# A change to a kernel

A Trainium2 kernel in raw Bass. Each change is traced through the code before it is run; then its result is given, and at the end why.

## The inputs

From the reference program:

~~~python
D_MODEL = 1024
BATCH = 1
SEQ = 1024
DEPTH = 1
DEC_BATCH = 8
DEC_SEQ = 16
PAST_LEN = 512
CHUNK = 64
N_MEM = 256
FOX_HEAD_DIM = 64
FOX_HEADS = D_MODEL // 128
FOX_WIDTH = FOX_HEADS * FOX_HEAD_DIM
POOL_WINDOWS = (2, 4, 8, 16)
POOL_GROUPS = 4
POOL_WIDTH = D_MODEL // 2
POOL_GROUP_DIM = POOL_WIDTH // POOL_GROUPS
POOL_HIST = 15
MEM_HEADS = 4
MEM_WIDTH = D_MODEL // 2
MEM_HEAD_DIM = MEM_WIDTH // MEM_HEADS
N_BRANCH = 3
D_FF = 4 * D_MODEL
Q_BLOCK = 128
EPS = 1e-6
FORGET_BIAS = 2.0
SPLIT_SIZES = (FOX_WIDTH, FOX_WIDTH, FOX_WIDTH, FOX_HEADS, POOL_WIDTH, MEM_WIDTH, N_BRANCH * D_MODEL)
IN_DIM = 3 * FOX_WIDTH + FOX_HEADS + POOL_WIDTH + MEM_WIDTH + N_BRANCH * D_MODEL
kernel_name = 'fox_pool_memory_hybrid_stream_step'
_drawn_inputs = setup_inputs
def setup_inputs(seed: int = 0) -> dict:
    key = jax.random.key(seed)
    ks = jax.random.split(key, 24)
    def nrm(k, shape, scale=1.0):
        return scale * jax.random.normal(k, shape, jnp.float32)
    D = D_MODEL
    return {
        'x_prompt': nrm(ks[0], (BATCH, SEQ, D)),
        'x_sample': nrm(ks[1], (DEC_BATCH, DEC_SEQ, D)),
        'mem_prompt': nrm(ks[2], (BATCH, N_MEM, D)),
        'cache_fox_k': nrm(ks[3], (DEPTH, DEC_BATCH, PAST_LEN, FOX_HEADS, FOX_HEAD_DIM)),
        'cache_fox_v': nrm(ks[4], (DEPTH, DEC_BATCH, PAST_LEN, FOX_HEADS, FOX_HEAD_DIM)),
        'cache_fox_logf': jax.nn.log_sigmoid(FORGET_BIAS + nrm(ks[5], (DEPTH, DEC_BATCH, PAST_LEN, FOX_HEADS), 0.5)),
        'cache_pool': nrm(ks[6], (DEPTH, DEC_BATCH, POOL_HIST, POOL_WIDTH)),
        'cache_mem_k': nrm(ks[7], (DEPTH, DEC_BATCH, N_MEM, MEM_HEADS, MEM_HEAD_DIM)),
        'cache_mem_v': nrm(ks[8], (DEPTH, DEC_BATCH, N_MEM, MEM_HEADS, MEM_HEAD_DIM)),
        'g_attn': 1.0 + nrm(ks[9], (DEPTH, D), 0.1),
        'w_in': nrm(ks[10], (DEPTH, D, IN_DIM), D ** -0.5),
        'b_f': FORGET_BIAS + nrm(ks[11], (DEPTH, FOX_HEADS), 0.1),
        'w_pool': nrm(ks[12], (DEPTH, POOL_GROUPS, POOL_GROUP_DIM, POOL_GROUP_DIM), POOL_GROUP_DIM ** -0.5),
        's_pool': 1.0 + nrm(ks[13], (DEPTH, POOL_WIDTH), 0.1),
        'g_mem': 1.0 + nrm(ks[14], (DEPTH, D), 0.1),
        'w_mkv': nrm(ks[15], (DEPTH, D, 2 * MEM_WIDTH), D ** -0.5),
        'w_br_fox': nrm(ks[16], (DEPTH, FOX_WIDTH, D), FOX_WIDTH ** -0.5),
        'w_br_pool': nrm(ks[17], (DEPTH, POOL_WIDTH, D), POOL_WIDTH ** -0.5),
        'w_br_mem': nrm(ks[18], (DEPTH, MEM_WIDTH, D), MEM_WIDTH ** -0.5),
        'w_out': nrm(ks[19], (DEPTH, D, D), D ** -0.5),
        'g_mlp': 1.0 + nrm(ks[20], (DEPTH, D), 0.1),
        'w_up': nrm(ks[21], (DEPTH, D, D_FF), D ** -0.5),
        'w_down': nrm(ks[22], (DEPTH, D_FF, D), D_FF ** -0.5),
        'g_final': 1.0 + nrm(ks[23], (D,), 0.1),
    }
def setup_inputs(seed=0):
    import zlib
    import numpy as np
    out = dict(_drawn_inputs(seed))
    spreads = {}
    factors = {}
    for name, (base, spread) in spreads.items():
        noise = np.random.default_rng([zlib.crc32(name.encode()), seed]).standard_normal(out[name].shape)
        drawn = base * np.exp(spread * noise) if base else spread * noise
        out[name] = __import__('jax').numpy.asarray(drawn.astype(out[name].dtype))
    for name, factor in factors.items():
        out[name] = (out[name] * factor).astype(out[name].dtype)
    return out
~~~

## The kernel

This version passes the check below. Parts that the changes do not touch are left out, as marked.

~~~python
from contextlib import ExitStack
from dataclasses import dataclass
import concourse.bass as bass
from concourse import mybir
ALU = mybir.AluOpType
ACT = mybir.ActivationFunctionType
F32 = mybir.dt.float32
F32R = mybir.dt.float32r
AX_X = mybir.AxisListType.X
P = 128
BIG = 2.0 ** 127
EPS = 1e-6
COMBOS = ((0, 0), (0, 1), (1, 0))
# ... lines 14 to 23 left out
def encoder_program(nc, x_prompt, x_sample, mem_prompt, cache_fox_k, cache_fox_v, cache_fox_logf, cache_pool,
# ... lines 25 to 28 left out
    D = x_prompt.shape[2]
    SEQ = x_prompt.shape[1]
    NB, NQ = x_sample.shape[0], x_sample.shape[1]
    PAST = cache_fox_k.shape[2]
    FH, FD = cache_fox_k.shape[3], cache_fox_k.shape[4]
    MH, MD = cache_mem_k.shape[3], cache_mem_k.shape[4]
    NMEM = mem_prompt.shape[1]
# ... lines 36 to 39 left out
    KT = D // P
    BT = FW // P
    QT = SEQ // P
    NT = QT + 1
    T = NT * P
    TB = T // 3
    MT = NMEM // P
    ST = PAST // P
    FT = DFF // P
    CH = 4
    NCH = FT // CH
# ... lines 51 to 57 left out
    win, wmkv, wout, wup, wdown = rows(w_in), rows(w_mkv), rows(w_out), rows(w_up), rows(w_down)
# ... lines 59 to 76 left out
    plan = []
    weights = []
    def add(kind, i, j=0, src=None, kt=KT, blocks=3, halves=None, hi=0, c=-1):
        last = plan[-1] if plan else None
        b = last.b + last.blocks if last else 0
        e = last.e + splits[-1] if last else 0
        if src is not None:
            c = len(weights)
            weights.append((src, kt))
        plan.append(Step(kind, i, j, c, b, blocks, e, halves or (2 * blocks if kt == KT else blocks)))
        splits.append(hi)
# ... lines 88 to 93 left out
    for g, ns in enumerate(((0, 1, 2), (3, 4, 5), (6, 7))):
        for n in ns:
            add("memkv", n, src=wmkv[:, :, (n % 2) * MH * MD + (n // 2) * P:(n % 2) * MH * MD + (n // 2 + 1) * P],
                blocks=1, halves=1)
# ... lines 98 to 116 left out
    for h in range(MH):
        add("qm", h, src=win[:, :, C_QM + h * P:C_QM + (h + 1) * P])
    for m in (1, 2):
        for n in range(KT):
            merge_tile(m, n)
    for n in range(KT):
        add("out", n, src=wout[:, :, n * P:(n + 1) * P])
    for it in range(NCH + 1):
# ... lines 125 to 131 stand in the diff
    over = {s.c: s.b + s.blocks for s in plan if s.c >= 0}
    beside = {}
    def put(where, *what):
        beside.setdefault(where, []).append(what)
    for n, what in enumerate(("neg", "plus", "logf", "scan", "turn", "tok", "cs")):
        put(("memkv", n + 1, 0, 0), "forget", what)
    for g in range(BT):
        put(("u", g + 1, 0, 0) if g + 1 < BT else ("q", 0, 0, 0), "pool", g)
# ... lines 140 to 153 left out
    for s in range(BT * QT + 3):
        put(where[7 + s], "mem", s)
    put(where[7 + BT * QT + 2], "first", 1, 0)
    put(where[7 + BT * QT + 3], "first", 1, 1)
    for s in range(3 * NB + 1):
        put(where[7 + BT * QT + 4 + s], "sample", 1, s)
    for g in range(BT):
        put(("gate", 2, 0, 1 + g), "refill", 1, g)
# ... lines 162 to 167 stand in the diff
        ps = ctx.enter_context(nc.psum_tensor("ps", [P, 8, 512], F32))
        BASE = (nc.sbuf_base + 31) // 32 * 32
        SIZE = 229120
        ctx.enter_context(nc.sbuf_tensor("map", [P, SIZE // 4], F32))
        def tensor(name, shape, at, dt=F32):
            size = 4
            for n in shape[1:]:
                size *= n
            assert at % 32 == 0 and at + size <= SIZE, (name, at, size)
            return nc.alloc_sbuf_tensor_at(name, shape, dt, offset=BASE + at)
        def parts(name, shape, at):
            size = 4
            for n in shape[1:]:
                size *= n
            return [tensor(f"{name}_hi", shape, at, F32R), tensor(f"{name}_lo", shape, at + size, F32R)]
        A_AT, X_AT, W_AT = 0, 8 * KT * T, 8 * KT * T + 8 * BT * T
        C_AT = W_AT + 6 * 4 * KT * P
# ... lines 185 to 189 left out
        ident = tensor("ident", [P, P], C_AT)
# ... lines 191 to 194 left out
        eps_t = tensor("eps_t", [P, 1], C_AT + 1664)
# ... lines 196 to 199 left out
        MX, NM, SUM, RC = [[small[:, 4 * i + k:4 * i + k + 1] for k in range(4)] for i in range(4)]
        PAD = small[:, 16:17]
        ident_2 = tensor("ident_2", [P, FD], C_AT + 1920, F32R)
        R_AT = C_AT + 2176
# ... lines 204 to 210 left out
        ME = [tensor(f"memn_{x}", [P, KT, NMEM], X_AT + 4 * T * (2 + BT * n), F32R) for n, x in enumerate(("hi", "lo"))]
# ... lines 212 to 245 left out
        QS = parts("qs", [P, BT, P], R3_AT + 5120)
        KS = parts("ks", [P, BT, P], R3_AT + 9216)
        sf = dict(kraw=tensor("foxs_kraw", [P, ST, 512], R_AT), kt=parts("foxs_kt", [P, 4, ST * P + NQ], R_AT + 8192),
                  qpad=parts("foxs_qpad", [P, 4 * (P + 2 * NQ)], R_AT + 25088),
                  bias=tensor("foxs_bias", [P, PAST + NQ], R_AT + 30208), om=tensor("foxs_om", [P, 512], R_AT + 32768),
# ... lines 251 to 275 left out
        H = tensor("h", [P, KT, T], X_AT)
        E_AT = R_AT + 8 * KT * T
        xtok = [tensor(f"xtok{k}", [P, NT, P], E_AT + 4608 * k) for k in range(2)]
        acc = tensor("h_acc", [P, T], E_AT + 9216)
        sq = [tensor(f"h_sq{k}", [P, TB], E_AT + 13824 + 1536 * k) for k in range(2)]
        ones = tensor("ones", [P, P], E_AT + 16896)
        AC = [parts(f"ff{k}", [P, CH, T], R_AT + 8 * CH * T * k) for k in range(2)]
        rstd = tensor("rstd", [P, T], E_AT + 9216)
        ff_r = [tensor(f"ff_r{k}", [P, TB], E_AT + 1536 * k) for k in range(2)]
# ... lines 285 to 291 stand in the diff
        raw_full = [sem(f"raw_full{k}") for k in range(2)]
        w_hi = [sem(f"w_hi{k}") for k in range(2)]
        w_lo = [sem(f"w_lo{k}") for k in range(2)]
        blk_over = sem("blk_over")
        bank_free = [sem(f"bank_free{k}") for k in range(3)]
        ev_hi = sem("ev_hi")
        g_in = group("g", "attn", "mem", "fin")
        xi = [sem(f"x_in_full{k}") for k in range(4)]
        xn = group("xn", "squared", "rooted", "recip", "scaled", "turned", "hi", "done")
# ... lines 301 to 304 left out
        tok_full = sem("tok_full")
        tok_stored = [sem(f"tok_stored{k}") for k in range(2)]
        kst_stored = sem("kst_stored")
        at_s = group("at", "s_over", "s_read", "negmax", "exp", "recip", "p_ready", "t_over", "pt_hi", "pt_lo",
                     "pv_over", "o_low", "o_done", "negc_in", "o_stored", "max")
        sa = group("sample", "k_in", "v_in", "vn_in", "bias_in", "q_clear", "q_pad", "kt_over", "kt_hi", "kt_lo",
                   "s_over", "masked", "s_read", "negmax", "exp", "recip", "p_ready", "pt_over", "pt_hi", "pt_lo",
                   "v_hi", "v_lo", "pv_over", "om", "ot_over", "o_hi", "o_done", "block", "block_step", "max", "k_new")
        mg = group("merge", "added", "hi", "lo")
        prod_stored = [sem(f"prod_stored{k}") for k in range(2)]
# ... lines 315 to 325 stand in the diff
            eng.wait_ge(bank_free[b % 3], b // 3 + 1)
        def finished(eng, b):
            eng.wait_ge(blk_over, b + 1)
        def cols(j):
            return slice(j * TB, (j + 1) * TB)
        def tok_use(kind, i, j):
# ... lines 332 to 351 left out
        def split_hi(act, c):
# ... lines 353 to 356 left out
            if c >= 2:
                act.wait_ge(blk_over, over[c - 2])
            nc.scalar.activation(W[c % 2][0][:, 0:kt, :], w_raw[c % 2][:, 0:kt, :], ACT.Copy).then_inc(w_hi[c % 2], 1)
        def split_lo(dve, c):
# ... lines 361 to 364 left out
            nc.vector.tensor_tensor(W[c % 2][1][:, 0:kt, :], w_raw[c % 2][:, 0:kt, :],
                                    W[c % 2][0][:, 0:kt, :].bitcast(F32), ALU.subtract).then_inc(w_lo[c % 2], 1)
        UNITS, PAIRS = 16 * BT, 8 * BT
        M_UNITS, M_PAIRS = MH * QT, MH * QT // 2
        def col(group_of, u):
            return group_of[u % 4]
        def turned_tiles():
            return ps[:, 2:4, :].rearrange("p a (x q) -> p (a x) q", q=P)
        def pooled_view(u):
            return u[:, 16 + SEQ:UW].rearrange("p (b t) -> p b t", b=NB)
        def norm_tile(t):
            if t < NT:
                return A, slice(t * P, (t + 1) * P), g_x, (xp_rows[:, t, :] if t < QT else xs_rows)
# ... lines 378 to 383 stand in the diff
            new: bool
            tiles: int
            heads: int
            q: list
            base: int
            kd: object
# ... lines 390 to 398 left out
        def _(sp):
            def load_tile(t):
                if t >= 4:
                    sp.wait_ge(xn["scaled"], t - 3)
# ... lines 403 to 405 left out
            sp.dma_start(g_x[:], g_attn.rearrange("l d -> (l d)").partition_broadcast(P)).then_inc(g_in["attn"], 16)
            for t in range(2, 4):
                load_tile(t)
            sp.dma_start(g_m[:], g_mem.rearrange("l d -> (l d)").partition_broadcast(P)).then_inc(g_in["mem"], 16)
# ... lines 410 to 504 left out
            def mem(s):
# ... lines 506 to 513 left out
                if s == 18:
                    sp.wait_ge(me["lo"], 3)
# ... lines 516 to 523 left out
            def beside_sp(what, *args):
                if what == "forget":
                    forget(*args)
                elif what == "fox":
                    fox(*args)
                elif what == "first" and args[1] == 1:
                    load_keys(samples[args[0]], 1)
                elif what == "sample":
                    sample(*args)
                elif what == "mem_parts":
# ... lines 534 to 539 stand in the diff
                elif n == 1:
                    emptied(sp, at["br", 2, KT - 1].b + 2)
                cs = slice(n * P, (n + 1) * P)
                sp.dma_start(xtok[n % 2][:, 0:QT, :], xp_rows[:, :, cs]).then_inc(ou[f"xtok_in{n % 2}"], 16)
                sp.dma_start(xtok[n % 2][:, QT, :], xs_rows[:, cs]).then_inc(ou[f"xtok_in{n % 2}"], 16)
            for s in plan[FIRST:]:
                for x in range(s.halves):
# ... lines 547 to 560 left out
                    if s.kind == "gate" and s.i and x >= 3:
# ... lines 562 to 568 left out
                        sp.dma_start(prev[i % 3][:], merged[s.i - 1, s.j, :, cols(x - 3)]).then_inc(prev_in[i % 3], 16)
# ... lines 570 to 574 left out
                    if s.kind in ("memturn", "kturn", "vturn") or s.kind == "qm" and x % 2:
# ... lines 576 to 580 left out
                        if s.kind == "memturn":
                            cs = slice(s.i // 2 * P, (s.i // 2 + 1) * P)
                            sp.dma_start((mv_out if s.i % 2 else mk_out)[:, :, cs], buf[:, 0:MT, :]).then_inc(stored, 16)
                        elif s.kind == "qm":
                            sp.dma_start(mem_q[:, s.i, cols(j)], buf[:].rearrange("p t c -> p (t c)")).then_inc(stored, 16)
# ... lines 586 to 591 left out
                    if s.kind == "br" and s.i < 2:
                        i = 3 * s.j + x
                        if s.i == 0:
                            emptied(sp, s.b + x)
                        else:
                            sp.wait_ge(mg["added"], i + 1)
                        src = (prod1 if s.i else prod0)[i % 2]
                        sp.dma_start(merged[s.i, s.j, :, cols(x)], src[:]).then_inc(prod_stored[i % 2], 16)
                if s.kind == "mix" and s.i == 0:
                    sp.wait_ge(po["tail"], BT)
                    sp.dma_start(new_pool_p.rearrange("l a j c -> (l a j) c"),
                                 p_tail[P - HIST:P, 0, :]).then_inc(po["stored"], 16)
# ... lines 604 to 619 stand in the diff
            sp.wait_ge(po["stored"], 16 * (1 + NB))
        @block.gpsimd
        def _(pool):
            step = [0]
            def then_next(ins):
                step[0] += 1
                ins.then_inc(consts_step, 1)
                pool.wait_ge(consts_step, step[0])
            nc.gpsimd.memset(eps_t[:], EPS)
# ... lines 629 to 672 left out
        def _(pe):
# ... lines 674 to 724 left out
            def fox(p, s):
                n = 16 * p
                def scores(u):
# ... lines 728 to 731 left out
                    for lo in range(0, keys, 512):
                        hi = min(lo + 512, keys)
# ... lines 734 to 740 left out
                def values(u):
# ... lines 742 to 745 left out
                    blocks = u % QT + 1
                    for x in range(blocks):
                        lo = P if x == blocks - 1 else 0
# ... lines 749 to 783 left out
            def sample(k, s):
                a, (i, part) = samples[k], divmod(s, 3)
                c, b = a.base + i, a.b
                def scores():
# ... lines 788 to 805 left out
                    for j in range(4):
                        pe.wait_ge(sa["kt_lo"], 4 * c + j + 1)
                        for n, (x, y) in enumerate(COMBOS):
                            first, end = j == 0 and n == 0, j == 3 and n == 2
# ... lines 810 to 814 left out
                def values():
                    pe.wait_ge(sa["pt_lo"], c)
                    pe.wait_ge(sa["v_lo"], c)
                    for n, (x, y) in enumerate(COMBOS):
                        for t in range(a.tiles):
                            end = n == 2 and t == a.tiles - 1 and not a.new
# ... lines 821 to 900 left out
            def x_turn(n):
                pe.wait_ge(ou[f"xtok_in{n % 2}"], 32 * (n // 2 + 1))
                if n:
                    pe.wait_ge(ou["x"], n)
                for t in range(NT):
                    last = nc.tensor.transpose(ps[:, t // 3, t % 3 * P:(t % 3 + 1) * P], xtok[n % 2][:, t, :], ident[:])
                last.then_inc(ou["turned"], 1)
            def rstd_sums():
                pe.wait_ge(ou["acc"], 3 * (KT - 1))
                pe.wait_ge(ou["x"], KT)
                for j in range(3):
                    last = nc.tensor.matmul(ps[:, j, 0:TB], ones[:], acc[:, cols(j)], start=True, stop=True)
                last.then_inc(ou["summed"], 1)
            def beside_pe(what, *args):
# ... lines 915 to 918 left out
                elif what == "fox":
                    fox(*args)
                elif what == "first":
                    turn_keys(samples[args[0]], 0, args[1])
                elif what == "sample":
                    sample(*args)
                elif what == "mem":
                    mem(*args)
                elif what == "x_turn":
# ... lines 928 to 933 stand in the diff
                b, k = s.b + j, s.c % 2
                if x == 0:
                    pe.wait_ge(w_lo[k], s.c // 2 + 1)
                if part == 0:
                    emptied(pe, b - 3)
                for t in range(part * kt // per, (part + 1) * kt // per):
                    for n, (a, z) in enumerate(COMBOS):
                        last = nc.tensor.matmul(bank(b)[:, 0:width], W[k][a][:, t, :],
                                                moving[z][:, t, j * width:(j + 1) * width],
                                                start=(t == 0 and n == 0), stop=(t == kt - 1 and n == 2))
                if part == per - 1:
                    last.then_inc(blk_over, 1)
            def turned(s, x):
                b = s.b + x
                emptied(pe, b - 3)
                dst = bank(b)
# ... lines 950 to 969 left out
                last.then_inc(blk_over, 1)
            def mixed(s, x):
# ... lines 972 to 978 left out
                last.then_inc(blk_over, 1)
            for s in plan[FIRST:]:
                for x in range(s.halves):
# ... lines 982 to 990 left out
                    elif s.kind == "br":
# ... lines 992 to 994 left out
                        elif s.j == 0:
                            pe.wait_ge(xr["lo"], BT if s.i == 1 else 2 * BT + 1)
                            if s.i == 1:
                                pe.wait_ge(sa["o_done"], NB)
                        product(s, x, X, kt=BT)
                    elif s.kind == "out":
                        if s.i == 0:
                            pe.wait_ge(mg["lo"], 3 * (KT - 1) + j + 1)
                        product(s, x, M)
                    elif s.kind == "up":
# ... lines 1005 to 1024 stand in the diff
                act.wait_ge(xi[t % 4], 16 * (t // 4 + 1))
                nc.scalar.activation(x_sq[:], x_in[t % 4][:], ACT.Square, accum_out=col(SUM, t)).then_inc(xn["squared"], 1)
                act.wait_ge(xn["squared"], t + 1)
                nc.scalar.activation(col(RC, t), col(SUM, t), ACT.Sqrt, bias=eps_t[:],
                                     scale=1.0 / D).then_inc(xn["rooted"], 1)
            def turned_hi(t):
                act.wait_ge(xn["turned"], t + 1)
                dst, tokens, _, _ = norm_tile(t)
                nc.scalar.activation(dst[0][:, :, tokens], norm_banks(t), ACT.Copy).then_inc(xn["hi"], 1)
            def early(s):
# ... lines 1035 to 1037 left out
                if s.kind == "forget":
                    if s.j == 0:
                        act.wait_ge(fs["b_in"], 16)
                    nc.scalar.activation(f_x[:, cols(s.j)], src[0:FH, :], ACT.Identity, bias=f_b[:]).then_inc(free, 1)
                else:
                    pool_in(s.j, src).then_inc(free, 1)
            def pool_in(j, src):
# ... lines 1045 to 1048 left out
                if j == 2:
                    nc.scalar.activation(u_f[:, 0:P], src[:, LAST - P:LAST], ACT.Copy)
                    nc.scalar.activation(u_f[:, P:2 * P], src[:, LAST:TB], ACT.Copy).then_inc(po["u"], 1)
# ... lines 1052 to 1083 left out
            def exponent(u, src, dst, scale):
# ... lines 1085 to 1090 left out
                bias = col(MX if u < UNITS else NM, u)
                nc.scalar.activation(dst, src, ACT.Exp, bias=bias, scale=scale,
                                     accum_out=col(SUM, u)).then_inc(at_s["exp"], 1)
# ... lines 1094 to 1154 left out
            def sample(k, s):
# ... lines 1156 to 1166 left out
                if part == 0 and i < NB:
                    if a.new:
                        act.wait_ge(sa["s_read"], c + 1)
                        nc.scalar.activation(p, p, ACT.Exp, bias=col(MX, c), scale=-1.0,
                                             accum_out=col(SUM, c)).then_inc(sa["exp"], 1)
                    else:
# ... lines 1173 to 1175 left out
                        nc.scalar.activation(p, ps[:, 2, 0:a.tiles * P], ACT.Exp, bias=col(NM, c), scale=M_SCALE,
                                             accum_out=col(SUM, c)).then_inc(sa["exp"], 1)
                    act.wait_ge(sa["recip"], c + 1)
                    nc.scalar.activation(p, p, ACT.Copy, scale=col(RC, c)).then_inc(sa["p_ready"], 1)
# ... lines 1180 to 1202 left out
            def refill(k, g):
                if g == 0:
                    act.wait_ge(xr["in"], 16 * BT * (k + 1))
                nc.scalar.activation(X[0][:, g, 0:SEQ], x_raw[:, g, 0:SEQ], ACT.Copy).then_inc(xr["hi"], 1)
                if k and g == BT - 1:
                    act.wait_ge(sa["o_done"], 2 * NB)
                    nc.scalar.activation(X[0][:, :, SEQ:T], sm["os"][:], ACT.Copy).then_inc(xr["hi"], 1)
            def rstd_root():
                act.wait_ge(ou["summed"], 1)
# ... lines 1212 to 1217 stand in the diff
                elif what == "pool":
                    pool_hi(*args)
                elif what == "fox":
                    fox(*args)
                elif what == "first":
                    keys_hi(samples[args[0]], 0, args[1])
                elif what == "sample":
                    sample(*args)
                elif what == "refill":
                    refill(*args)
                elif what == "mem_parts":
                    mem_parts()
                elif what == "mem":
# ... lines 1231 to 1236 stand in the diff
                free = bank_free[b % 3]
                if s.kind == "out":
                    emptied(act, b)
                    nc.scalar.activation(A[0][:, s.i, cols(j)], H[:, s.i, cols(j)], ACT.Copy,
                                         scale=g_col[:, s.i:s.i + 1]).then_inc(ou["hg_hi"], 1)
                    if s.i == 0:
                        nc.scalar.activation(acc[:, cols(j)], H[:, 0, cols(j)], ACT.Square).then_inc(ou["sq"], 1)
                    else:
                        if 3 * s.i + j >= 5:
                            act.wait_ge(ou["acc"], 3 * s.i + j - 4)
                        nc.scalar.activation(sq[(3 * s.i + j) % 2][:], H[:, s.i, cols(j)],
                                             ACT.Square).then_inc(ou["sq"], 1)
                    return
                if s.kind == "up":
                    i = 3 * (CH * s.i + s.j) + j
                    emptied(act, b)
                    nc.scalar.activation(AC[s.i % 2][0][:, s.j, cols(j)], ff_r[i % 2][:], ACT.Square).then_inc(ff["hi"], 1)
                    return
                if s.kind == "br":
                    if s.i == 2:
                        i = 3 * s.j + j
# ... lines 1258 to 1264 stand in the diff
                    if s.i >= 2:
                        finished(act, at["memturn", s.i - 2, 0].b)
                        if s.i % 2 == 0:
                            act.wait_ge(kst_stored, 16 * (s.i // 2))
                    nc.scalar.activation(kst[s.i % 2][:], src[:, 0:NMEM], ACT.Copy).then_inc(free, 1)
                elif s.kind in ("memturn", "kturn"):
                    n = tok_use(s.kind, s.i, j)
# ... lines 1272 to 1274 left out
                    nc.scalar.activation(tok[n % 2][:, 0:w, :], src[:, 0:w * P].rearrange("p (t c) -> p t c", c=P),
                                         ACT.Copy).then_inc(tok_full, 1)
                    act.wait_ge(tok_full, n + 1)
                    act.sem_inc(free, 1)
                elif s.kind == "qm":
# ... lines 1280 to 1283 left out
                    nc.scalar.activation(tok_q[n % 2][:].rearrange("p t c -> p (t c)"), src,
                                         ACT.Copy).then_inc(tok_full, 1)
# ... lines 1286 to 1292 left out
                elif s.kind in ("q", "k"):
                    dst, rest, scale = (fq, QS, FD ** -0.5) if s.kind == "q" else (fk, KS, 1.0)
# ... lines 1295 to 1307 left out
                elif s.kind == "vturn":
                    w = min(3, QT - 3 * j)
                    nc.scalar.activation(fv[:, 3 * j:3 * j + w, 0:4:3, :],
                                         src[:, 0:w * P].rearrange("p (t h c) -> p t h c", c=FD, h=2),
                                         ACT.Copy).then_inc(ev_hi, 1)
                elif s.kind == "mix":
                    if s.i == 0 and j == 0:
                        act.wait_ge(consts_in, 32)
                    nc.scalar.activation(X[0][:, s.i, cols(j)], src, ACT.Copy,
                                         scale=s_col[:, s.i:s.i + 1]).then_inc(ev_hi, 1)
                elif s.kind == "gate":
# ... lines 1319 to 1326 left out
                    nc.scalar.activation((gate1 if s.i else gate0)[:, cols(j)], src, ACT.Tanh,
                                         scale=0.5).then_inc(free, 1)
            for s in plan[FIRST:]:
                per = s.halves // s.blocks
                for x in range(s.halves):
# ... lines 1332 to 1335 left out
                    if s.kind == "out" and x == 0:
                        act.wait_ge(ou["turned"], s.i + 1)
                        if s.i == 0:
                            finished(act, s.b - 1)
                            act.wait_ge(consts_in, 32)
                        nc.scalar.activation(H[:, s.i, :].rearrange("p (j t) -> p j t", j=3), ps[:, 0:3, 0:TB],
# ... lines 1342 to 1354 stand in the diff
            nc.vector.tensor_copy(ident_r[:], ident[:])
            nc.vector.tensor_tensor(ident_2[:], ident[:, 0:FD], ident[:, FD:P], ALU.add)
            def scaled(t):
                dve.wait_ge(xn["rooted"], t + 1)
                nc.vector.reciprocal(col(NM, t), col(RC, t)).then_inc(xn["recip"], 1)
                dve.wait_ge(xn["recip"], t + 1)
                if t >= 3:
                    dve.wait_ge(xn["turned"], t - 2)
                if t == 0:
                    dve.wait_ge(g_in["attn"], 16)
                if t == NT:
                    dve.wait_ge(g_in["mem"], 16)
                nc.vector.scalar_tensor_tensor(out=xs[t % 3][:], in0=x_in[t % 4][:], scalar=col(NM, t),
                                               in1=norm_tile(t)[2][:], op0=ALU.mult,
                                               op1=ALU.mult).then_inc(xn["scaled"], 1)
            def turned_lo(t):
                dst, tokens, _, _ = norm_tile(t)
                dve.wait_ge(xn["hi"], t + 1)
                nc.vector.tensor_tensor(dst[1][:, :, tokens], norm_banks(t), dst[0][:, :, tokens].bitcast(F32),
                                        ALU.subtract).then_inc(xn["done"], 1)
# ... lines 1375 to 1392 left out
            nc.vector.tensor_reduce(mask_new[:], f_m4[:].rearrange("p h q -> p q h"), AX_X,
                                    ALU.add).then_inc(fs["mask_sum"], 1)
# ... lines 1395 to 1427 left out
            def pool_means(g):
# ... lines 1429 to 1440 left out
                for x in range(g + 1):
                    dst, d = u_t[1 + x % 2], 2 ** x
# ... lines 1443 to 1464 left out
            def reciprocal(u):
                dve.wait_ge(at_s["exp"], u + 1)
                nc.vector.reciprocal(col(RC, u), col(SUM, u)).then_inc(at_s["recip"], 1)
# ... lines 1468 to 1502 left out
                    nc.vector.tensor_tensor(dst[1][:], src[:], dst[0][:].bitcast(F32), ALU.subtract).then_inc(me["lo"], 1)
# ... lines 1504 to 1537 left out
            def queries(a, i):
# ... lines 1539 to 1541 left out
                for x in range(2):
                    w = P + NQ * per
                    for h in range(per):
                        r = slice(P // per * h, P // per * (h + 1))
                        dst = a.b["qpad"][x][r, :].rearrange("p (j w) -> p j w", w=w)[:, :, h * NQ:(h + 1) * NQ]
# ... lines 1547 to 1565 left out
            def sample(k, s):
# ... lines 1567 to 1581 left out
                if part == 0 and i < NB and a.new:
                    dve.wait_ge(sa["bias_in"], 16 * (c + 1))
                    new = b["bias"][:, a.tiles * P:a.width()]
# ... lines 1585 to 1591 left out
                    nc.vector.tensor_tensor_reduce(out=b["p"][:].rearrange(two, a=2), in0=ps[:, 2:4, 0:a.width() // 2],
                                                   in1=b["bias"][:].rearrange(two, a=2), scale=-1.0, scalar=3.0e38,
                                                   op0=ALU.add, op1=ALU.min,
                                                   accum_out=col(MX, c)).then_inc(sa["s_read"], 1)
# ... lines 1596 to 1600 left out
                if part == 0 and i < NB:
                    dve.wait_ge(sa["exp"], c + 1)
                    nc.vector.reciprocal(col(RC, c), col(SUM, c)).then_inc(sa["recip"], 1)
# ... lines 1604 to 1630 left out
            def refill(k, g):
                n = k * BT + g + 1
                dve.wait_ge(xr["hi"], n)
                nc.vector.tensor_tensor(X[1][:, g, 0:SEQ], x_raw[:, g, 0:SEQ], X[0][:, g, 0:SEQ].bitcast(F32),
                                        ALU.subtract).then_inc(xr["lo"], 1)
                if k and g == BT - 1:
                    dve.wait_ge(xr["hi"], n + 1)
                    nc.vector.tensor_tensor(X[1][:, :, SEQ:T], sm["os"][:], X[0][:, :, SEQ:T].bitcast(F32),
                                            ALU.subtract).then_inc(xr["lo"], 1)
            def rstd_recip():
# ... lines 1641 to 1646 stand in the diff
                elif what == "pool":
                    pool_means(*args)
                elif what == "fox":
                    fox(*args)
                elif what == "first":
                    first(*args)
                elif what == "sample":
                    sample(*args)
                elif what == "refill":
                    refill(*args)
                elif what == "mem_parts":
                    mem_parts()
                elif what == "mem":
# ... lines 1660 to 1665 stand in the diff
                free = bank_free[b % 3]
                if s.kind in ("q", "k"):
                    dst, rest, scale = (fq, QS, FD ** -0.5) if s.kind == "q" else (fk, KS, 1.0)
                    dve.wait_ge(ev_hi, s.e + j + 1)
                    high, low = dst if s.kind == "q" else (dst, dst)
                    for h in range(2):
                        r, other = slice(FD * h, FD * (h + 1)), slice(FD * (1 - h), FD * (2 - h))
# ... lines 1673 to 1681 left out
                elif s.kind == "v":
# ... lines 1683 to 1688 left out
                    nc.vector.tensor_copy(vf[:, cols(j)], src).then_inc(free, 1)
                elif s.kind == "vturn":
# ... lines 1691 to 1695 left out
                    nc.vector.tensor_tensor(fv[:, 3 * j:3 * j + w, 1:3, :],
                                            src[:, 0:w * P].rearrange("p (t h c) -> p t h c", c=FD, h=2),
                                            fv[:, 3 * j:3 * j + w, 0:4:3, :].bitcast(F32), ALU.subtract).then_inc(free, 1)
                elif s.kind == "mix":
                    dve.wait_ge(ev_hi, s.e + j + 1)
                    nc.vector.scalar_tensor_tensor(out=X[1][:, s.i, cols(j)], in0=src, scalar=s_col[:, s.i:s.i + 1],
                                                   in1=X[0][:, s.i, cols(j)].bitcast(F32), op0=ALU.mult,
                                                   op1=ALU.subtract).then_inc(free, 1)
                elif s.kind == "br":
# ... lines 1705 to 1714 left out
                    gate, dst = (gate1, prod1[i % 2]) if s.i else (gate0, prod0[i % 2])
                    finished(dve, b)
                    nc.vector.scalar_tensor_tensor(out=dst[:], in0=gate[:, cols(j)], scalar=1.0, in1=src, op0=ALU.add,
                                                   op1=ALU.mult).then_inc(free, 1)
# ... lines 1719 to 1722 left out
                    nc.vector.tensor_tensor(dst[:], dst[:], prev[i % 3][:], ALU.add).then_inc(mg["added"], 1)
                    if s.i == 2:
                        dve.wait_ge(mg["hi"], i + 1)
                        nc.vector.scalar_tensor_tensor(out=M[1][:, s.j, cols(j)], in0=dst[:], scalar=0.5,
                                                       in1=M[0][:, s.j, cols(j)].bitcast(F32), op0=ALU.mult,
                                                       op1=ALU.subtract).then_inc(mg["lo"], 1)
                elif s.kind == "out":
                    if j == 0:
                        dve.wait_ge(ou["x"], s.i + 1)
                    finished(dve, b)
                    h = H[:, s.i, cols(j)]
                    nc.vector.tensor_tensor(h, src, h, ALU.add).then_inc(free, 1)
                    dve.wait_ge(ou["hg_hi"], 3 * s.i + j + 1)
                    nc.vector.scalar_tensor_tensor(out=A[1][:, s.i, cols(j)], in0=h, scalar=g_col[:, s.i:s.i + 1],
                                                   in1=A[0][:, s.i, cols(j)].bitcast(F32), op0=ALU.mult,
                                                   op1=ALU.subtract).then_inc(ou["hg_lo"], 1)
                    if s.i:
                        dve.wait_ge(ou["sq"], 3 * s.i + j + 1)
                        nc.vector.tensor_tensor(acc[:, cols(j)], acc[:, cols(j)], sq[(3 * s.i + j) % 2][:],
                                                ALU.add).then_inc(ou["acc"], 1)
                elif s.kind == "up":
                    i = 3 * (CH * s.i + s.j) + j
                    if i < 3:
                        dve.wait_ge(ou["rstd"], i + 1)
                    finished(dve, b)
                    nc.vector.scalar_tensor_tensor(out=ff_r[i % 2][:], in0=src, scalar=0.0, in1=rstd[:, cols(j)],
                                                   op0=ALU.max, op1=ALU.mult).then_inc(free, 1)
                    emptied(dve, b)
                    nc.vector.tensor_tensor(ff_a[i % 2][:], ff_r[i % 2][:], ff_r[i % 2][:], ALU.mult).then_inc(ff["a"], 1)
                    dve.wait_ge(ff["a"], i + 1)
# ... lines 1753 to 1761 stand in the diff
                for x in range(s.halves):
                    for what in beside.get((s.kind, s.i, s.j, x), ()):
                        beside_dve(*what)
                    if x == 0 and s.c >= 2:
# ... lines 1766 to 1781 stand in the diff
_OUTS = [(1, 1024, 1024), (8, 16, 1024), (1, 1, 1024, 8, 64), (1, 1, 1024, 8, 64), (1, 1, 1024, 8), (1, 1, 15, 512),
         (1, 1, 256, 4, 128), (1, 1, 256, 4, 128), (1, 8, 16, 8, 64), (1, 8, 16, 8, 64), (1, 8, 16, 8), (1, 8, 15, 512)]
def kernel(**inputs):
    import numpy as _np
    import concourse.bacc as _bacc
    from concourse import mybir as _mybir
    from concourse.bass_utils import run_bass_kernel_spmd as _run
    nc = _bacc.Bacc("TRN2", target_bir_lowering=False, num_devices=1, dynamic_dma_scratch_size=64)
    arrays, args = {}, []
    for name in _INS:
        a = _np.ascontiguousarray(inputs[name])
        arrays[f"in_{name}_dram"] = a
        args.append(nc.dram_tensor(f"in_{name}_dram", a.shape, _mybir.dt.from_np(a.dtype), kind="ExternalInput").ap())
    for i, shape in enumerate(_OUTS):
        args.append(nc.dram_tensor(f"out_{i}_dram", shape, _mybir.dt.float32, kind="ExternalOutput").ap())
# ... lines 1797 to 1799 left out
~~~

## The check

Each version is built for the chip and then run in the instruction-level simulator with its race detector on. The run must end, and the outputs must be finite and agree with the reference within bounds. A version can fail by a data race, a semaphore race, a deadlock, NaN or inf, wrong values, a read of memory that it has not written, or a refusal by the build. The simulator fills memory that was never written with NaN and refuses most reads of bytes that still belong to an earlier tile. The race detector takes semaphore waits and drains, with what follows from them, as order. Queue order serves between TensorE's matmuls and transposes, except in the row-tile case below; on another engine it does not order a compute instruction's write after an earlier compute instruction's read, whatever the distance. It also counts as data races, when nothing orders them, two engines on one PSUM bank and 32-partition quadrant, reads included; two matmuls from different row tiles of one tiling mode into one bank and quadrant; and two Pool instructions in which different Q7 cores both read or both write the same 16 partitions, the cores being counted from each operand's start partition. A wait on an engine's compute instruction covers its earlier compute instructions. Most reads of SBUF or PSUM bytes last written under another tensor's name are refused, padding included.

## Change 1, to the kernel above

~~~diff
--- before.py
+++ after.py
@@ -125,7 +125,11 @@
         if it < NCH:
             for j in range(CH):
                 add("up", it, j, src=wup[:, :, (it * CH + j) * P:(it * CH + j + 1) * P])
-        if it:
+        if it == NCH:
+            for j in range(3):
+                for n in range(KT):
+                    add("last", j, n, blocks=1, halves=1)
+        elif it:
             for n in range(KT):
                 add("down", it - 1, n, src=wdown[:, (it - 1) * CH:it * CH, n * P:(n + 1) * P], kt=CH)
     at = {(s.kind, s.i, s.j): s for s in plan}
@@ -162,6 +166,11 @@
     for n in range(KT):
         put(("gate", 2, KT - 1, 5) if n == 0 else ("out", n - 1, 0, 5), "x_turn", n)
     put(("up", 0, 0, 1), "rstd")
+    put(("down", NCH - 2, 1, 0), "last_in")
+    for q in range(4):
+        put(("down", NCH - 2, q + 4, 0), "last_parts", q)
+    for t in range(6):
+        put(("last", t // 3 + 1, 2 * (t % 3) + 1, 0), "fin", t)
     with ExitStack() as ctx:
         def sem(name):
             return ctx.enter_context(nc.semaphore(name))
@@ -285,7 +294,9 @@
         ff_a = [tensor(f"ff_a{k}", [P, TB], E_AT + 3072 + 1536 * k) for k in range(2)]
         g_y = tensor("gfin", [P, D], R_AT)
         y_sq = tensor("fin_sq", [P, D], R_AT + 4096)
-        y_t = [tensor(f"fin_y{k}", [P, D], R_AT + 8192 + 4096 * k) for k in range(2)]
+        y_t = [tensor(f"fin_y{k}", [P, D], R_AT + 8192 + 4096 * k) for k in range(3)]
+        last_raw = tensor("w_last_raw", [P, CH, D], A_AT)
+        LW = parts("w_last", [P, CH, D], A_AT + 4 * CH * D)
         def group(tag, *names):
             return {n: sem(f"{tag}_{n}") for n in names}
         consts_made, consts_step, consts_in = sem("consts_made"), sem("consts_step"), sem("consts_in")
@@ -315,11 +326,12 @@
         prev_in = [sem(f"prev_in{k}") for k in range(3)]
         me = group("mem", "in", "hi", "lo", "q_in0", "q_in1", "q_hi", "q_lo")
         xr = group("refill", "in", "hi", "lo")
-        ou = group("out", "xtok_in0", "xtok_in1", "turned", "x", "hg_hi", "hg_lo", "sq", "acc", "ones", "summed",
+        ou = group("out", "xtok_in0", "xtok_in1", "turned", "x", "hg_hi", "hg_lo", "sq", "acc", "summed",
                    "rooted", "rstd")
         ff = group("ffn", "a", "hi", "lo")
-        fin = group("fin", "turned", "squared", "rooted", "recip", "y")
-        y_stored = [sem(f"y_stored{k}") for k in range(2)]
+        fin = group("fin", "turned", "y")
+        y_stored = [sem(f"y_stored{k}") for k in range(3)]
+        lw = group("w_last", "in", "hi", "lo")
         def bank(b):
             return ps[:, 5 + b % 3, :]
         def emptied(eng, b):
@@ -378,6 +390,11 @@
             return ME, slice((t - NT) * P, (t - NT + 1) * P), g_m, mem_rows[:, t - NT, :]
         def norm_banks(t):
             return ps[:, 2 * (t % 2):2 * (t % 2) + 2, :].rearrange("p a (b c) -> p (a b) c", c=P)
+        def fin_banks(t):
+            k = 2 * (t % 2) if t < NT - 1 else 4
+            return ps[:, k:k + 2, :].rearrange("p a (b c) -> p (a b) c", c=P)
+        def last_piece(q):
+            return slice(q * D // 4, (q + 1) * D // 4)
         @dataclass
         class Samples:
             b: dict
@@ -534,6 +551,11 @@
                     mem_parts()
                 elif what == "mem":
                     mem(*args)
+                elif what == "last_in":
+                    last_in()
+            def last_in():
+                finished(sp, at["up", NCH - 1, CH - 1].b + 2)
+                sp.dma_start(last_raw[:], wdown[:, (NCH - 1) * CH:NCH * CH, :]).then_inc(lw["in"], 16)
             def load_xtok(n):
                 if n >= 2:
                     sp.wait_ge(ou["turned"], n - 1)
@@ -604,16 +626,16 @@
                     for i in range(NB):
                         sp.dma_start(new_pool_s.rearrange("l b j c -> (l b) j c")[i],
                                      p_tail[(i + 1) * NQ - HIST:(i + 1) * NQ, 1, :]).then_inc(po["stored"], 16)
-                if s.kind == "down" and s.i == NCH - 1 and s.j == 0:
+                if s.kind == "last" and s.i == 0 and s.j == 0:
                     finished(sp, s.b - 1)
                     sp.dma_start(g_y[:], g_final.partition_broadcast(P)).then_inc(g_in["fin"], 16)
             yp_rows = y_prompt.rearrange("a (t p) d -> p (a t) d", p=P)
             for t in range(NT):
                 sp.wait_ge(fin["y"], t + 1)
                 dst = yp_rows[:, t, :] if t < QT else y_sample.rearrange("b q d -> (b q) d")
-                sp.dma_start(dst, y_t[t % 2][:]).then_inc(y_stored[t % 2], 16)
-            sp.wait_ge(y_stored[0], 16 * ((NT + 1) // 2))
-            sp.wait_ge(y_stored[1], 16 * (NT // 2))
+                sp.dma_start(dst, y_t[t % 3][:]).then_inc(y_stored[t % 3], 16)
+            for n in range(3):
+                sp.wait_ge(y_stored[n], 16 * NT // 3)
             for n in range(2):
                 sp.wait_ge(tok_stored[n], tok_by[n])
             sp.wait_ge(fs["stored"], 32)
@@ -928,6 +950,30 @@
                     x_turn(*args)
                 elif what == "rstd":
                     rstd_sums()
+                elif what == "fin":
+                    fin_turn(*args)
+            def fin_turn(t):
+                emptied(pe, at["last", t // 3, KT - 1].b)
+                if t == NT - 1:
+                    emptied(pe, plan[-1].b - 1)
+                    emptied(pe, plan[-1].b - 2)
+                elif t >= 2:
+                    pe.wait_ge(fin["y"], t - 1)
+                for n in range(KT):
+                    last = nc.tensor.transpose(fin_banks(t)[:, n, :], H[:, n, t * P:(t + 1) * P], ident[:])
+                last.then_inc(fin["turned"], 1)
+            def last_product(s):
+                if s.i == 0 and s.j % 2 == 0:
+                    pe.wait_ge(lw["lo"], s.j // 2 + 1)
+                if s.j == 0:
+                    pe.wait_ge(ff["lo"], 3 * CH * (NCH - 1) + 3 * (CH - 1) + s.i + 1)
+                emptied(pe, s.b - 3)
+                for t in range(CH):
+                    for n, (a, z) in enumerate(COMBOS):
+                        last = nc.tensor.matmul(bank(s.b)[:, 0:TB], LW[a][:, t, s.j * P:(s.j + 1) * P],
+                                                AC[(NCH - 1) % 2][z][:, t, cols(s.i)], start=(t == 0 and n == 0),
+                                                stop=(t == CH - 1 and n == 2))
+                last.then_inc(blk_over, 1)
             def product(s, x, moving, kt=KT, width=TB):
                 per = s.halves // s.blocks
                 j, part = divmod(x, per)
@@ -1005,20 +1051,16 @@
                         if s.i == 0 and s.j == 0:
                             pe.wait_ge(ou["hg_lo"], 3 * (KT - 1) + j + 1)
                         product(s, x, A)
+                    elif s.kind == "last":
+                        last_product(s)
                     elif s.kind == "down":
                         if s.j == 0:
                             pe.wait_ge(ff["lo"], 3 * CH * s.i + 3 * (CH - 1) + j + 1)
                         product(s, x, AC[s.i % 2], kt=CH)
                     else:
                         product(s, x, A)
-            end = plan[-1]
-            for t in range(NT):
-                emptied(pe, end.b + t // 3)
-                if t >= 2:
-                    pe.wait_ge(fin["y"], t - 1)
-                for n in range(KT):
-                    last = nc.tensor.transpose(norm_banks(t)[:, n, :], H[:, n, t * P:(t + 1) * P], ident[:])
-                last.then_inc(fin["turned"], 1)
+            for t in range(6, NT):
+                fin_turn(t)
         @block.scalar
         def _(act):
             def stats(t):
@@ -1212,6 +1254,16 @@
                 for j in range(3):
                     nc.scalar.activation(rstd[:, cols(j)], ps[:, j, 0:TB], ACT.Sqrt, bias=eps_t[:],
                                          scale=1.0 / D).then_inc(ou["rooted"], 1)
+            def last_hi(q):
+                act.wait_ge(lw["in"], 16)
+                nc.scalar.activation(LW[0][:, :, last_piece(q)], last_raw[:, :, last_piece(q)], ACT.Copy).then_inc(lw["hi"], 1)
+            def fin_stats(t):
+                act.wait_ge(fin["turned"], t + 1)
+                nc.scalar.activation(y_sq[:], fin_banks(t).rearrange("p b c -> p (b c)"), ACT.Square,
+                                     accum_out=col(SUM, t)).then_inc(xn["squared"], 1)
+                act.wait_ge(xn["squared"], NT + MT + t + 1)
+                nc.scalar.activation(col(RC, t), col(SUM, t), ACT.Sqrt, bias=eps_t[:],
+                                     scale=1.0 / D).then_inc(xn["rooted"], 1)
             def beside_act(what, *args):
                 if what == "forget":
                     forget(*args)
@@ -1231,6 +1283,10 @@
                     mem(*args)
                 elif what == "rstd":
                     rstd_root()
+                elif what == "last_parts":
+                    last_hi(*args)
+                elif what == "fin":
+                    fin_stats(*args)
             def leave(s, j):
                 b, width = s.b + j, min(TB, SEQ - j * TB)
                 src = bank(b)[:, 0:TB]
@@ -1258,7 +1314,7 @@
                         act.wait_ge(mg["added"], 3 * KT + i + 1)
                         nc.scalar.activation(M[0][:, s.j, cols(j)], prod1[i % 2][:], ACT.Copy, scale=0.5).then_inc(mg["hi"], 1)
                     return
-                if s.kind in ("v", "down"):
+                if s.kind in ("v", "down", "last"):
                     return
                 finished(act, b)
                 if s.kind == "memkv":
@@ -1342,13 +1398,8 @@
                                              ACT.Copy).then_inc(ou["x"], 1)
                     if x % per == per - 1:
                         leave(s, x // per)
-            for t in range(NT):
-                act.wait_ge(fin["turned"], t + 1)
-                nc.scalar.activation(y_sq[:], norm_banks(t).rearrange("p b c -> p (b c)"), ACT.Square,
-                                     accum_out=col(SUM, t)).then_inc(fin["squared"], 1)
-                act.wait_ge(fin["squared"], t + 1)
-                nc.scalar.activation(col(RC, t), col(SUM, t), ACT.Sqrt, bias=eps_t[:],
-                                     scale=1.0 / D).then_inc(fin["rooted"], 1)
+            for t in range(6, NT):
+                fin_stats(t)
         @block.vector
         def _(dve):
             dve.wait_ge(consts_made, 1)
@@ -1641,6 +1692,21 @@
                 for j in range(3):
                     dve.wait_ge(ou["rooted"], j + 1)
                     nc.vector.reciprocal(rstd[:, cols(j)], rstd[:, cols(j)]).then_inc(ou["rstd"], 1)
+            def last_lo(q):
+                dve.wait_ge(lw["hi"], q + 1)
+                nc.vector.tensor_tensor(LW[1][:, :, last_piece(q)], last_raw[:, :, last_piece(q)],
+                                        LW[0][:, :, last_piece(q)].bitcast(F32), ALU.subtract).then_inc(lw["lo"], 1)
+            def fin_out(t):
+                if t == 0:
+                    dve.wait_ge(g_in["fin"], 16)
+                dve.wait_ge(xn["rooted"], NT + MT + t + 1)
+                nc.vector.reciprocal(col(NM, t), col(RC, t)).then_inc(xn["recip"], 1)
+                dve.wait_ge(xn["recip"], NT + MT + t + 1)
+                if t >= 3:
+                    dve.wait_ge(y_stored[t % 3], 16 * (t // 3))
+                nc.vector.scalar_tensor_tensor(out=y_t[t % 3][:], scalar=col(NM, t), in1=g_y[:],
+                                               in0=fin_banks(t).rearrange("p b c -> p (b c)"), op0=ALU.mult,
+                                               op1=ALU.mult).then_inc(fin["y"], 1)
             def beside_dve(what, *args):
                 if what == "forget":
                     forget(*args)
@@ -1660,6 +1726,10 @@
                     mem(*args)
                 elif what == "rstd":
                     rstd_recip()
+                elif what == "last_parts":
+                    last_lo(*args)
+                elif what == "fin":
+                    fin_out(*args)
             def leave(s, j):
                 b, width = s.b + j, min(TB, SEQ - j * TB)
                 src = bank(b)[:, 0:TB]
@@ -1753,9 +1823,9 @@
                     dve.wait_ge(ff["hi"], i + 1)
                     nc.vector.tensor_tensor(AC[s.i % 2][1][:, s.j, cols(j)], ff_a[i % 2][:],
                                             AC[s.i % 2][0][:, s.j, cols(j)].bitcast(F32), ALU.subtract).then_inc(ff["lo"], 1)
-                elif s.kind == "down":
+                elif s.kind in ("down", "last"):
                     finished(dve, b)
-                    h = H[:, s.j, cols(j)]
+                    h = H[:, s.j, cols(j if s.kind == "down" else s.i)]
                     nc.vector.tensor_tensor(h, src, h, ALU.add).then_inc(free, 1)
             for s in plan[FIRST:]:
                 per = s.halves // s.blocks
@@ -1766,16 +1836,8 @@
                         split_lo(dve, s.c + 1)
                     if x % per == per - 1:
                         leave(s, x // per)
-            dve.wait_ge(g_in["fin"], 16)
-            for t in range(NT):
-                dve.wait_ge(fin["rooted"], t + 1)
-                nc.vector.reciprocal(col(NM, t), col(RC, t)).then_inc(fin["recip"], 1)
-                dve.wait_ge(fin["recip"], t + 1)
-                if t >= 2:
-                    dve.wait_ge(y_stored[t % 2], 16 * (t // 2))
-                nc.vector.scalar_tensor_tensor(out=y_t[t % 2][:], scalar=col(NM, t), in1=g_y[:],
-                                               in0=norm_banks(t).rearrange("p b c -> p (b c)"), op0=ALU.mult,
-                                               op1=ALU.mult).then_inc(fin["y"], 1)
+            for t in range(6, NT):
+                fin_out(t)
 _INS = ['x_prompt', 'x_sample', 'mem_prompt', 'cache_fox_k', 'cache_fox_v', 'cache_fox_logf', 'cache_pool',
         'cache_mem_k', 'cache_mem_v', 'g_attn', 'w_in', 'b_f', 'w_pool', 's_pool', 'g_mem', 'w_mkv', 'w_br_fox',
         'w_br_pool', 'w_br_mem', 'w_out', 'g_mlp', 'w_up', 'w_down', 'g_final']
~~~

### Trace

**Step 1. Hunks.**
- Plan: `down` for group 7 becomes 24 `last` steps (3 column blocks × 8 tiles), one block each, `c=-1`.
- `put` calls: `last_in`, `last_parts` 0..3, `fin` 0..5.
- Tensors: third `y_t`; `last_raw`, `LW` at `A_AT`.
- Semaphores: `ou["ones"]`, `fin` squared/rooted/recip dropped; third `y_stored`, `lw` in/hi/lo added.
- `fin_banks` (tile 8 on banks 4-5), `last_piece`.
- SP: `last_in`; `g_y` load at `last(0,0)`; stores modulo 3.
- PE: `fin_turn`, `last_product`, tail only t=6..8.
- ACT: `last_hi`, `fin_stats`, `xn` counts; `last` returns from `leave`.
- DVE: `last_lo`, `fin_out`, `leave` for `last`.

**Step 2. Plan and keys.** KT=8, CH=4, NCH=8, NT=9, MT=2, TB=384. At `it`=7: up(7,0..3), then down(6,0..7). At `it`=8: last(0,0)..last(2,7). `last` has `src=None`, so c=-1, and one half. Keys down(6,1), down(6,4..7), last(1,1/3/5), last(2,1/3/5) all exist. The weight list is 8 shorter; the final weighted step is still followed by the `s.c + 1` call, and its guard lies in lines left out, as do the dispatch lines of PE, ACT and SP.

**Step 3. Space and overlays.** `last_raw` is 4·4·1024 = 16384 bytes at A_AT; `LW` hi ends at 32768, lo at 49152. `X_AT` is 8·8·1152 = 73728, so H is not touched. These bytes are A hi (0..36864) and the start of A lo. `y_t[2]` covers R_AT+16384..20480, inside `AC[0]` (36864 bytes). `AC[1]`, which the last product reads, starts at R_AT+36864. No overlap there.

**Step 4. Is A still read when `last_raw` lands?** Readers are the `up` products. `finished(sp, at["up", NCH - 1, CH - 1].b + 2)` is the third block of up(7,3), the final reader. The A writes by ACT and reads by DVE precede `hg_lo`, on which PE waited. ACT's `act.wait_ge(lw["in"], 16)` inherits that chain, so its writes over A bytes are ordered too. DVE waits `lw["hi"] >= q+1`, also behind it.

**Step 5. Can SP stall there for ever?** It waits at down(6,1) for up(7,3), two weights earlier. PE needs that weight, its splits and emptied banks, and those come from steps before down(6,1). ACT blocks on `lw["in"]` only at down(6,4), after SP's step. No cycle appears in printed lines.

**Step 6. Pieces against products.** `last_piece(q)` is 256 columns, two tiles. At last(0,0), PE waits lo ≥ 1; at (0,2) ≥ 2; at (0,6) ≥ 4. Tiles 0-1, 2-3, 6-7 match. For i=1,2 all pieces are already there. The weight rows `(NCH-1)*CH:NCH*CH` are 28:32, the old slice for group 7. LW is F32R, written by ACT Copy and a DVE subtract, the same formation as W.

**Step 7. `ff["lo"]`.** The wait is 84+9+i+1 = 94+i. The up(7,3,j) block has index 93+j and makes the count 94+j. For i=0, 1, 2 the waits are 94, 95, 96, out of 96. Earlier inner tiles come first on DVE. Exact.

**Step 8. Block banks.** Let B be last(0,0).b. Product b waits `emptied(b-3)`; DVE `leave` waits `finished(b)` and increments `bank_free[b % 3]` once; ACT returns without incrementing. H columns use `cols(s.i)`, width 384, same as the moving slice. For DVE's in-place read of H written in down(6,0): PE waited emptied(B-3), the first block of down(6,7), so the earlier write is covered.

**Step 9. Transposes.** Tile 0 at last(1,1), block B+9: PE waits emptied(B+7), the final j=0 update. DVE has already passed B+8 before its `fin_out(0)`, whichever side of the product PE's hook falls. Tile 3 at last(2,1), block B+17, waits B+15. Tile 5 at last(2,5) likewise. Tiles 6-8 wait B+23. PE reads columns of block t//3 while DVE writes only later blocks: disjoint bytes.

**Step 10. PSUM.** Tiles 0,1 use banks 0-1 and 2-3. Tile 2 waits y ≥ 1, tile 7 waits y ≥ 6 (tile 5 out). A `y` count implies ACT's read through `rooted`. Does tile 8 on banks 4-5 collide with a block in bank 5? It waits for plan[-1].b, b-1 and b-2, so all of banks 5-7 are drained. Bank 4's earlier users lie behind the ACT and DVE chains that fed `ff`. ACT and DVE read one tile in sequence, never together.

**Step 11. Reused columns, with tile 8 lacking its own y wait.** SUM[0], RC[0], NM[0] were last read for tile 4. ACT waits turned ≥ 9; PE issued tile 7 before it after y ≥ 6, hence DVE's tile 4 and 5 work is complete. DVE's write of NM[0] waits `rooted`, behind that chain. Tile 4 itself waits y ≥ 3, covering tile 0. `y_sq` rewrites follow the wait on `squared`.

**Step 12. Shared `xn` counts.** The norms cover NT+MT = 11 tiles, each adding one to squared, rooted and recip on ACT, ACT and DVE. Final tile 0 waits 12, tile 8 waits 20. The same engine increments each name in both phases, so no foreign increment can satisfy them. `scaled` is untouched, so SP's waits are unaffected.

**Step 13. Final buffers.** The `g_y` load waits finished(B-1), the end of down(6,7), so `AC[0]` is dead. `y_sq` and `y_t` writes come after turned ≥ 1, later still. DVE waits `g_in["fin"]` at t=0. For t=3 it waits `y_stored[0]` ≥ 16, for t=8 `y_stored[2]` ≥ 32. SP reaches the store loop after its plan loop, whose only visible `last` wait is B-1, so fin_out(3) inside the plan does not deadlock. The final waits are 144//3 = 48 per buffer, three stores each. The stt has one PSUM input and one SBUF tensor: legal.

**Step 14. Removed names.** Of the dropped fin names, every printed use is replaced. `ou["ones"]` has no printed use; `rstd_sums` waits on acc and x. Whether a hidden line uses it cannot be seen. Semaphores: four dropped, four added.

**Step 15. Weighing.** No printed access is left unordered, and no count is off. The riskiest new access is `last_raw`/`LW` over A, closed by `finished(sp, at["up", NCH - 1, CH - 1].b + 2)`; next is tile 8 in bank 5, closed by the three `emptied` waits. What remains is hidden dispatch code and a hidden use of `ones`. The forecast is that the version passes.

Verdict before the run: it passes the check (chance of passing: 88 in 100).

### Result

The version passed the check.

## Why change 1 passed

A near version failed with a semaphore race:

~~~text
SemaphoreRace: DVE (I-21167) waits for semaphore $247 y_stored0 >= 16, which can be met by SP (I-1134) (incremented it to 16) and also by SP (I-1138) (incremented it to 32): on hardware the wait may pass after either.
~~~

From that version to this one:

~~~diff
--- before.py
+++ after.py
@@ -295,5 +295,5 @@
         g_y = tensor("gfin", [P, D], R_AT)
         y_sq = tensor("fin_sq", [P, D], R_AT + 4096)
-        y_t = [tensor(f"fin_y{k}", [P, D], R_AT + 8192 + 4096 * k) for k in range(4)]
+        y_t = [tensor(f"fin_y{k}", [P, D], R_AT + 8192 + 4096 * k) for k in range(3)]
         last_raw = tensor("w_last_raw", [P, CH, D], A_AT)
         LW = parts("w_last", [P, CH, D], A_AT + 4 * CH * D)
@@ -331,5 +331,5 @@
         ff = group("ffn", "a", "hi", "lo")
         fin = group("fin", "turned", "y")
-        y_stored = [sem(f"y_stored{k}") for k in range(2)]
+        y_stored = [sem(f"y_stored{k}") for k in range(3)]
         lw = group("w_last", "in", "hi", "lo")
         def bank(b):
@@ -634,7 +634,7 @@
                 sp.wait_ge(fin["y"], t + 1)
                 dst = yp_rows[:, t, :] if t < QT else y_sample.rearrange("b q d -> (b q) d")
-                sp.dma_start(dst, y_t[t % 4][:]).then_inc(y_stored[t % 2], 16)
-            sp.wait_ge(y_stored[0], 16 * ((NT + 1) // 2))
-            sp.wait_ge(y_stored[1], 16 * (NT // 2))
+                sp.dma_start(dst, y_t[t % 3][:]).then_inc(y_stored[t % 3], 16)
+            for n in range(3):
+                sp.wait_ge(y_stored[n], 16 * NT // 3)
             for n in range(2):
                 sp.wait_ge(tok_stored[n], tok_by[n])
@@ -1703,7 +1703,7 @@
                 nc.vector.reciprocal(col(NM, t), col(RC, t)).then_inc(xn["recip"], 1)
                 dve.wait_ge(xn["recip"], NT + MT + t + 1)
-                if t >= 4:
-                    dve.wait_ge(y_stored[t % 2], 16 * (t // 2 - 1))
-                nc.vector.scalar_tensor_tensor(out=y_t[t % 4][:], scalar=col(NM, t), in1=g_y[:],
+                if t >= 3:
+                    dve.wait_ge(y_stored[t % 3], 16 * (t // 3))
+                nc.vector.scalar_tensor_tensor(out=y_t[t % 3][:], scalar=col(NM, t), in1=g_y[:],
                                                in0=fin_banks(t).rearrange("p b c -> p (b c)"), op0=ALU.mult,
                                                op1=ALU.mult).then_inc(fin["y"], 1)
~~~

The easiest place to break was the recycling of the output buffers, whose stores now overlap the last products. The code pairs one semaphore with each of three buffers: SP runs `sp.dma_start(dst, y_t[t % 3][:]).then_inc(y_stored[t % 3], 16)`, and DVE waits `y_stored[t % 3], 16 * (t // 3)` before it rewrites the buffer. At t=3 only the store of tile 0 can have raised `y_stored[0]`. The store of tile 3 waits for `fin["y"]` at 4, which comes after that wait. Each semaphore thus has at most one store in flight at its wait.

The near version had four buffers on two semaphores. At t=4 DVE waited for `y_stored[0]` at 16 * (4 // 2 - 1) = 16. Tiles 0 and 2 both raise that semaphore, and the store of tile 2 needs only `fin["y"]` at 3, so both could be in flight. This matches the message: `y_stored0 >= 16` could be met by SP's I-1134 or I-1138. The message does not name the tiles; tiles 0 and 2 are the likely pair.

The rule comes from the message and from the Trainium skill's DMA page. Two DMAs in flight that share a semaphore can fill one count from both; the page's advice is one semaphore per in-flight slot. No chip run is shown for either version.

The trace in hindsight. The forecast was right. Step 13 comes nearest to the decision: it pairs t=3 with `y_stored[0]` at 16, t=8 with `y_stored[2]` at 32, and three stores per buffer with 48, and all three recount correctly. It tests the values and the deadlock but never asks which stores could meet a wait, which is what the near version got wrong. Steps 2 and 14 left dispatch lines and a hidden use of `ou["ones"]` open; the pass settles that this build and run do not trip on them. Step 10 rested on unseen lines for bank 4's earlier users; the run showed no conflict there.

To carry over. When output buffers and their completion semaphores are recounted, check for each wait that every DMA able to raise the same semaphore that the wait does not count is issued only after the wait passes or after the increments that the wait counts, besides checking the count itself.
